# A change to a kernel

A Trainium2 kernel in raw Bass. Each change is traced through the code before it is run; then its result is given, and at the end why.

## The inputs

From the reference program:

~~~python
D_MODEL = 1024
BATCH = 1
SEQ = 1024
DEPTH = 1
DEC_BATCH = 8
DEC_SEQ = 1
PAST_LEN = 8192
PAGE_SIZE = 128
D_MIX = 2 * D_MODEL
D_SSD = D_MIX // 2
SSD_HEAD_DIM = 64
SSD_HEADS = D_SSD // SSD_HEAD_DIM
SSD_STATE = 128
SSD_GROUPS = 2
CONV_K = 4
SSD_CONV_DIM = D_SSD + 2 * SSD_GROUPS * SSD_STATE
D_MLSTM = D_MIX - D_SSD
MLSTM_HEADS = 4
MLSTM_DK = D_MLSTM // MLSTM_HEADS
MLSTM_DV = D_MLSTM // MLSTM_HEADS
CHUNK = 128
PEER_HEADS = 8
PEER_NKEYS = 128
PEER_EXPERTS = PEER_NKEYS * PEER_NKEYS
PEER_DKEY = 256
PEER_TOPK = 16
PEER_BLOCK = 256
ALPHA = (2.0 * DEPTH) ** 0.25
BETA = (8.0 * DEPTH) ** -0.25
LN_EPS = 1e-5
IN_SPLITS = (D_SSD, SSD_CONV_DIM, SSD_HEADS, D_MLSTM, D_MLSTM, D_MLSTM, MLSTM_HEADS, MLSTM_HEADS)
IN_COLS = sum(IN_SPLITS)
kernel_name = 'hybrid_ssd_mlstm_peer_step'
~~~

The reference program's inputs, by name, type and shape:

~~~text
x_prompt: float32 [1, 1024, 1024]
x_sample: float32 [8, 1, 1024]
state_ssd: float32 [1, 8, 16, 64, 128]
state_ssd_conv: float32 [1, 8, 3, 1536]
state_mlstm_c: float32 [1, 8, 4, 256, 256]
state_mlstm_n: float32 [1, 8, 4, 256]
state_mlstm_m: float32 [1, 8, 4]
state_mlstm_conv: float32 [1, 8, 3, 1024]
w_in: float32 [1, 1024, 5656]
conv_ssd_w: float32 [1, 4, 1536]
conv_ssd_b: float32 [1, 1536]
dt_bias: float32 [1, 16]
a_log: float32 [1, 16]
d_skip: float32 [1, 16]
ssd_norm_g: float32 [1, 1024]
conv_m_w: float32 [1, 4, 1024]
conv_m_b: float32 [1, 1024]
w_mq: float32 [1, 4, 256, 256]
w_mk: float32 [1, 4, 256, 256]
b_igate: float32 [1, 4]
b_fgate: float32 [1, 4]
mlstm_norm_g: float32 [1, 4, 256]
w_out: float32 [1, 2048, 1024]
ln1_g: float32 [1, 1024]
ln1_b: float32 [1, 1024]
peer_wq: float32 [1, 1024, 2048]
peer_keys: float32 [1, 8, 2, 128, 128]
peer_u: float32 [1, 16384, 1024]
peer_v: float32 [1, 16384, 1024]
ln2_g: float32 [1, 1024]
ln2_b: float32 [1, 1024]
~~~

## The kernel

This version passes the check below. Parts that the changes do not touch are left out, as marked.

~~~python
import concourse.bass as bass
from concourse import mybir
from concourse.alu_op_type import AluOpType as ALU
from contextlib import ExitStack
import numpy as np
P = 128
D = 1024
KD = D // P
SEQ = 1024
CH = 128
NCH = SEQ // CH
NSMP = 8
NTOK = SEQ + NSMP
NPAD = SEQ + CH
NH, HD, NST, NG = 16, 64, 128, 2
MH, DK = 4, 256
KT = DK // P
# ... lines 18 to 47 left out
def inner(eng, outer, n):
    if isinstance(outer, int):
# ... lines 50 to 53 left out
def free(eng, sem, value):
    if not isinstance(value, int) or value > 0:
        eng.wait_ge(sem, value)
def build(nc, a, o):
# ... lines 58 to 70 left out
    with top:
# ... lines 72 to 79 left out
        PB = top.enter_context(nc.psum_tensor("PB", [P, 8, 512], f32))
# ... lines 81 to 83 left out
        with ExitStack() as ctx:
            def sb(name, shape, dt=f32):
                return ctx.enter_context(nc.sbuf_tensor(name, shape, dt))
# ... lines 87 to 102 left out
            t3 = sb("t3", [MH, NTOK])
            mrun = sb("mrun", [MH, NTOK])
            nacs, bcs, wlog, mt = t1, t3, fr, t2[0:MH, :]
# ... lines 106 to 121 left out
            s_ch, s_cp = ([sem(f"chan_weights_{what}{i}") for i in range(2)] for what in ("high_part", "split"))
            s_th, s_tp = ([sem(f"tok_weights_{what}{i}") for i in range(2)] for what in ("high_part", "split"))
# ... lines 124 to 144 left out
            with nc.Block() as block:
# ... lines 146 to 231 left out
                def _(act):
                    for k in range(KD):
                        act.wait_ge(s_x[k % 4], 16 * (k // 4 + 1))
                        nc.scalar.copy(xh[:, k, :], xst[k % 4]).then_inc(s_xh, 1)
                    act.wait_ge(s_rw, 1)
                    for dst, lo in ((dtr, 0), (ir, 32), (fr, 64)):
                        last = nc.scalar.copy(dst[:, :].rearrange("p (a n) -> p a n", a=3), PB[lo:lo + dst.shape[0], 5:8, 0:TN])
# ... lines 239 to 243 left out
                    ch.link(nc.scalar.activation(t3[:, :], t3[:, :], ACT.Exp, scale=-1.0))
                    nc.scalar.activation(t1[:, :], t1[:, :], ACT.Ln, bias=1.0)
                    nc.scalar.activation(t3[:, :], t3[:, :], ACT.Ln, bias=1.0).then_inc(s_l1, 1)
                    act.wait_ge(s_z0, 1)
                    for i in steps(act, NCT // 2):
                        for q in range(2):
# ... lines 250 to 252 left out
                            nc.scalar.copy(xp[q][:, 3:3 + 2 * TN].rearrange("p (a n) -> p a n", a=2), PB[:, 3 * q:3 * q + 2, 0:TN])
                            nc.scalar.copy(xp[q][:, 3 + 2 * TN:3 + SEQ], PB[:, 3 * q + 2, 0:SEQ - 2 * TN])
                            nc.scalar.copy(xps[q][:, 3, :], PB[:, 3 * q + 2, SEQ - 2 * TN:TN]).then_inc(s_ev[q], 1)
# ... lines 256 to 262 left out
                            act.dma_start(cht_d[:, :, bass.ds(2 * i + q, 1), :].rearrange("c p a t -> p (c a) t"),
                                          cv[q][:, 0:SEQ].rearrange("p (c t) -> p c t", t=CH)).then_inc(s_st[q], 16)
                            act.dma_start(chs_d[:, bass.ds(2 * i + q, 1), :].rearrange("p a t -> p (a t)"), cv[q][:, SEQ:NTOK]).then_inc(s_st[q], 16)
# ... lines 266 to 272 left out
                    def w_store(i, q):
# ... lines 274 to 277 left out
                        nc.scalar.copy(wps[q], two(6)).then_inc(s_pe[q], 1)
                        act.wait_ge(s_pe[q], i + 1)
                        act.dma_start(wp_d[bass.ds(2 * i + q, 1), :, :, :].rearrange("a p k n -> p (a k) n"),
                                      wps[q].rearrange("p (k n) -> p k n", k=KD)).then_inc(s_ps[q], 16)
                    for third, func in enumerate((ACT.Silu, ACT.Copy, ACT.Sigmoid)):
                        for i in steps(act, (third + 1) * NTB // 6, third * NTB // 6):
                            for u in range(18):
# ... lines 285 to 290 left out
                                act.dma_start(tok_d[bass.ds(i, 1), t * CH:t * CH + n, q * TW:(q + 1) * TW].rearrange("a t n -> t (a n)"),
# ... lines 292 to 305 left out
                def _(pool):
# ... lines 307 to 311 left out
                    def split(parts, src, half, done, n):
                        pool.sem_inc(s_go, 1)
                        nc.gpsimd.tensor_copy(parts[0][:, :, :], src).then_inc(half, 1)
                        pool.wait_ge(half, n)
                        nc.gpsimd.tensor_tensor(parts[1][:, :, :], src, parts[0][:, :, :].bitcast(f32), ALU.subtract).then_inc(done, 1)
                    pool.wait_ge(s_wr, 16)
                    split(wrp, wrow, s_rh, s_rp, 1)
                    for i in steps(pool, NCT // 2):
                        for q in range(2):
                            pool.wait_ge(s_w[q], 16 * (i + 1))
                            free(pool, s_mm[q], i)
                            split(wch[q], wcr[q][:, :, :], s_ch[q], s_cp[q], i + 1)
                    for i in steps(pool, NTB // 2):
                        for q in range(2):
                            pool.wait_ge(s_tw[q], 16 * (i + 1))
                            free(pool, s_tm[(2, 5)[q]], 3 * i - 1 + q)
                            split(wtk[q], wtr[q][:, :, :], s_th[q], s_tp[q], i + 1)
                @block.vector
                def _(dve):
# ... lines 331 to 346 left out
                    nc.vector.scalar_tensor_tensor(t3[:, :], fr[:, :], -1.0, fr[:, :], ALU.mult, ALU.max).then_inc(s_abs, 1)
                    dve.wait_ge(s_l1, 1)
                    nc.vector.scalar_tensor_tensor(dtr[:, :], dtr[:, :], 0.0, t1[:, :], ALU.max, ALU.add)
                    ch.link(nc.vector.scalar_tensor_tensor(fr[:, :], fr[:, :], 0.0, t3[:, :], ALU.min, ALU.subtract))
# ... lines 351 to 397 left out
def build_scan(nc, a, o, ctx, sem, PB, ident, two, wo, s_wo, mt0, cht_d, chs_d, tok_d, rows_d, rows_s_d, bc_d, mixt_d):
    f32 = mybir.dt.float32
    ACT = mybir.ActivationFunctionType
    AX = mybir.AxisListType.X
    V, S, G, T = nc.vector, nc.scalar, nc.gpsimd, nc.tensor
    B = NSMP
    def sb(name, shape, dt=f32):
        return ctx.enter_context(nc.sbuf_tensor(name, shape, dt))
    def sb2(name, shape):
        return [sb(f"{name}{q}", shape) for q in range(2)]
    wmq, wmk = sb("wmq", [P, MH, KT, DK]), sb("wmk", [P, MH, KT, DK])
    rb = sb("rb", [P, R_DT, CH])
    vb0, cs0, st0, bb0 = sb("vb0", [P, D]), sb("cs0", [P, MH * KT, DK]), sb("st0", [P, 8, NST]), sb("bb0", [P, 4 * P])
    cht = sb("cht", [P, NCT, CH])
    qT, kT = sb("qT", [P, MH * KT, CH]), sb("kT", [P, MH * KT, CH])
# ... lines 413 to 415 left out
    def wide(ap, n):
        return ap.unsqueeze(2).to_broadcast([ap.shape[0], ap.shape[1], n])
    gs, gm, dsk = sb("gs", [P, D]), sb("gm", [P, D]), sb("dsk", [P, NH])
    maskp, onec = sb("maskp", [P, CH]), sb("onec", [P, 1])
    zo = sb("zo", [P, 4, 512])
    v1 = sb("v1", [P, MH, DK + 1])
# ... lines 422 to 425 left out
    e_de, e_ws = sb2("e_de", [P, NH]), sb2("e_ws", [P, MH])
    btok = sb("btok", [P, NG * NST])
    xtok, xdt, xdec, dx = (sb(n, [P, D]) for n in ("xtok", "xdt", "xdec", "dx"))
    kw = sb("kw", [P, D])
    hT, cst, nst = sb("hT", [P, D]), sb("cst", [P, MH * KT, DK + 1]), sb("nst", [P, MH * KT])
    ysb, yst, sq, og = (sb(n, [P, D]) for n in ("ysb", "yst", "sq", "og"))
    nx, num = sb("nx", [P, MH, DK + 1]), sb("num", [P, MH, DK + 1])
    den = sb("den", [P, 8])
    stt, mv, rs = sb("stt", [P, MH, 6]), sb("mv", [P, MH, 2]), sb("rs", [P, 5])
    mix, mixT = sb("mix", [P, 2 * D]), sb("mixT", [P, 16, CH])
    chs = sb("chs", [P, NCT, B])
    rsb = sb("rsb", [P, NROW, B])
    dts, dsc = sb("dts", [P, 8, B]), sb("dsc", [P, 8])
    scl = sb("scl", [P, 36, B])
    nas, wos, ks, dxt, qs = (scl[:, lo:hi, :] for lo, hi in ((0, 8), (8, 12), (12, 20), (20, 28), (28, 36)))
    wss = sb("wss", [P, MH, B])
    bcsb = sb("bcsb", [B, 4 * P])
    bb, st = [bb0, sb("bb1", [P, 4 * P])], [st0, sb("st1", [P, 8, NST])]
    cs, vb = [cs0, sb("cs1", [P, MH * KT, DK])], [vb0, sb("vb1", [P, D])]
# ... lines 445 to 450 stand in the diff
    s = {n: sem("scan_" + n) for n in (
        "w wqk setup mask rows ch rb v zo pe_a pe_b pe_bk act_k pe_kk pe_st pe_tr pe_y pe_ys pe_hn pe_ni pe_nx pe_c1 pe_c2 "
        "act_xt act_small act_l act_qk act_l2 act_mt act_nx dve_l pool_arg pool_xdec pool_dx pool_hs pool_og "
# ... lines 454 to 460 stand in the diff
    DVE_LINKS = 10
    def gate_y(ch, r, z, y):
        ch.link(V.tensor_tensor(y, y, z, ALU.mult))
        V.tensor_tensor_reduce(out=sq[0:r, :], in0=y, in1=y, scale=1.0 / D, scalar=EPS,
                               op0=ALU.mult, op1=ALU.add, accum_out=rs[0:r, 0:1])
    def masked_rows(dve, i):
        dve.wait_ge(s["rb"], 16 * (i + 1))
        if i == 0:
            dve.wait_ge(s["mask"], 2)
        free(dve, s["pe_ni"], i)
        V.tensor_tensor(L[:, :, :], rb[:, 0:NH + MH, :],
                        maskp[:, :].unsqueeze(1).to_broadcast([P, NH + MH, CH]), ALU.add).then_inc(s["dve_l"], 1)
    def head_out(dve, ch, r, em, n, y, num, qn, den, og):
        for h in range(MH):
            V.bn_stats(stt[0:r, h, :], num[:, h, 0:DK])
        ch.link_plain(V.scalar_tensor_tensor(den[:, 4:8], qn, -1.0, qn, ALU.mult, ALU.max))
        for h in range(MH):
            V.bn_aggr(mv[0:r, h, :], stt[0:r, h, :])
        ch.link(V.tensor_tensor(den[:, 4:8], den[:, 4:8], em, ALU.max))
        ch.link(V.reciprocal(den[:, 4:8], den[:, 4:8]))
        ch.link(V.tensor_tensor(den[:, 0:4], den[:, 4:8], den[:, 4:8], ALU.mult))
        ch.link(V.tensor_tensor(rs[0:r, 1:5], mv[0:r, :, 1], den[:, 0:4], ALU.mult))
# ... lines 483 to 486 left out
        ch.link(V.tensor_tensor(rs[0:r, 1:5], rs[0:r, 1:5], den[:, 4:8], ALU.mult))
        free(dve, s["pe_tr"], n)
        for h in range(MH):
            last = V.tensor_scalar(num[:, h, 0:DK], num[:, h, 0:DK],
# ... lines 491 to 494 left out
        V.tensor_tensor(heads(mix[0:r, D:2 * D], DK), num[:, :, 0:DK], heads(og, DK), ALU.mult).then_inc(s["dve_mix"], 1)
# ... lines 496 to 505 left out
    def mix_store(act, r, n):
# ... lines 507 to 510 left out
        for j in range(4):
            last = S.copy(mixT[:, 4 * j:4 * j + 4, 0:r], PB[:, 4 + j, :].rearrange("p (a n) -> p a n", n=CH)[:, :, 0:r])
# ... lines 513 to 515 left out
    def by_head(ap):
        return ap.rearrange("p (h k) b -> p h k b", k=KT)
    def groups(ap):
        return ap.rearrange("p (g r) n -> p g r n", g=NG)
    with nc.Block() as block:
        @block.sync
        def _(sp):
            for i, q in pairs():
# ... lines 524 to 538 left out
                for j in range(2):
                    sp.dma_start(v1[:, 2 * j:2 * j + 2, 0:DK], tok_d[2 + j, bass.ds(i * CH, CH), :].rearrange("t (h n) -> t h n", n=DK)).then_inc(s["v"], 16)
                if i == 0:
                    sp.wait_ge(ss["bcd"], 16)
                free(sp, s_out[q], 16 * (i - q))
                sp.dma_start(st[q][:, :, :], a["ssd_state"][bass.ds(i, 1)].rearrange("b (j p) n -> p (b j) n", p=P)).then_inc(s_in[q], 16)
                sp.dma_start(bb[q][:, :], bc_d[bass.ds(i, 1)].rearrange("b a n -> (b a n)").partition_broadcast(P)).then_inc(s_in[q], 16)
                sp.dma_start(cs[q][:, :, :], a["c_state"][bass.ds(i, 1)].rearrange("b (j p) v -> p (b j) v", p=P)).then_inc(s_in[q], 16)
                sp.dma_start(vb[q][:, :].rearrange("p (j n) -> p j n", j=2),
                             tok_d[2:4, bass.ds(i + SEQ, 1), :].rearrange("j b n -> (j b) n").partition_broadcast(P)).then_inc(s_in[q], 16)
                free(sp, s["dve_mix"], i)
                sp.sem_inc(s["passed"], 1)
                for j in (0, 4):
                    sp.dma_start(zo[:, j // 2:j // 2 + 2, :], tok_d[j:j + 2, bass.ds(i * CH, CH), :].rearrange("j t n -> t j n")).then_inc(s["zo"], 16)
# ... lines 553 to 557 left out
            sp.wait_ge(ss["outer"], NCH - 1)
# ... lines 559 to 564 left out
            for dst, j in ((z_s, 0), (o_s, 4)):
                sp.dma_start(dst.rearrange("p (j n) -> p j n", j=2),
                             tok_d[j:j + 2, SEQ:NTOK, :].rearrange("j t n -> t j n")).then_inc(ss["zo"], 16)
            sp.wait_ge(s["pe_ys"], NCH)
            sp.wait_ge(s_out[0], 16 * NCH)
            sp.wait_ge(ss["red"], NCH - 1)
            late_w_out(2)
            sp.wait_ge(s["pe_nx"], NCH)
            late_w_out(3)
            sp.wait_ge(s["pe_ni"], NCH)
            sp.wait_ge(s["stored"], 16)
            sp.dma_start(mt0[:, :, :], mixt_d[0, :, 0:12, :]).then_inc(s["mt0"], 16)
            sp.wait_ge(s["mt0"], 16)
            sp.wait_ge(s_wo[3], 16)
        @block.tensor
        def _(pe):
            def sample_start():
                pe.wait_ge(ss["ld"], 16 * 9)
                for g in range(4):
                    last = T.transpose(PB[0:B, 6, g * P:(g + 1) * P], chs[:, BT0 + g, :], ident[:, :])
                last.then_inc(ss["bct"], 1)
                for w, bank in ((wmq, 4), (wmk, 5)):
                    for h in range(MH):
                        for e in range(KT):
                            for k in range(KT):
                                last = T.matmul(PB[:, bank, (h * KT + e) * B:(h * KT + e + 1) * B], w[:, h, k, e * P:(e + 1) * P],
# ... lines 591 to 596 stand in the diff
                pe.wait_ge(s["rows"], 16 * (i + 1))
                pe.sem_inc(s["passed"], 1)
                T.transpose(PB[:, 2, 256:256 + NROW], rows[:, :], ident[0:NROW, 0:NROW])
                pe.wait_ge(s["ch"], 16 * (i + 1))
                for g in range(NG):
# ... lines 602 to 608 stand in the diff
                free(pe, s["dve_c2"], i)
                if i == 0:
                    pe.wait_ge(s["wqk"], 32)
                for w, b, done in ((wmk, 6, "pe_bk"), (wmq, 4, "pe_b")):
                    for h in range(MH):
                        for e in range(KT):
                            for k in range(KT):
                                last = T.matmul(two(b)[:, (h * KT + e) * CH:(h * KT + e + 1) * CH],
                                                w[:, h, k, e * P:(e + 1) * P], cht[:, UT0 + h * KT + k, :],
                                                start=k == 0, stop=k == KT - 1)
                    last.then_inc(s[done], 1)
                pe.wait_ge(s["act_k"], i + 1)
                pe.sem_inc(s["passed"], 1)
                for j in range(MH * KT):
                    last = T.transpose(two(0)[:, j * P:(j + 1) * P], kT[:, j, :], ident[:, :])
                last.then_inc(s["pe_kk"], 1)
                pe.wait_ge(s["act_qk"], i + 1)
                for h in range(MH):
                    for k in range(KT):
                        last = T.matmul(PB[:, 2, h * CH:(h + 1) * CH], kT[:, h * KT + k, :], qT[:, h * KT + k, :],
                                        start=k == 0, stop=k == KT - 1)
                last.then_inc(s["pe_st"], 1)
                if i == 0:
                    sample_start()
                else:
                    mix_transposes(pe, P, i - 1)
                pe.wait_ge(s["dve_mm"], i + 1)
                pe.wait_ge(s["dve_kw"], i + 1)
# ... lines 637 to 642 stand in the diff
                    last = T.matmul(PB[:, 4 + g, :], cht[:, CT0 + g, :], hT[:, g * 512:(g + 1) * 512], start=True, stop=True)
                last.then_inc(s["pe_ys"], 1)
                pe.wait_ge(s["pool_xdec"], i + 1)
                for g in range(NG):
# ... lines 647 to 653 stand in the diff
                last.then_inc(s["pe_nx"], 1)
                pe.wait_ge(s["dve_ys"], i + 1)
                pe.wait_ge(s["dve_h"], i + 1)
                pe.wait_ge(s["v"], 32 * (i + 1))
                for h in range(MH):
                    last = T.matmul(PB[:, 4 + h, 0:DK + 1], L[:, NH + h, :], v1[:, h, :], start=True, stop=True)
                last.then_inc(s["pe_ni"], 1)
                pe.wait_ge(s["act_nx"], i + 1)
                for j in range(4):
                    last = T.matmul(PB[:, j, 0:DK + 1], kw[:, j * P:(j + 1) * P], v1[:, j // KT, :], start=True, stop=True)
                last.then_inc(s["pe_c1"], 1)
                pe.wait_ge(s["dve_num"], i + 1)
# ... lines 666 to 681 stand in the diff
            for j in range(8):
                T.matmul(two(4)[0:B, j * P:(j + 1) * P], ysc[:, j, :], ident[:, :], start=True, stop=False)
                last = T.matmul(two(4)[0:B, j * P:(j + 1) * P], ych[:, j, :], ident[:, :], start=False, stop=True)
            last.then_inc(ss["den"], 1)
            def first_mix(j):
                if j % 4 == 0:
                    pe.wait_ge(s_wo[j // 4], 16)
# ... lines 689 to 694 stand in the diff
            mix_transposes(pe, P, NCH - 1)
            for j in range(3, 9):
                first_mix(j)
            pe.wait_ge(s["act_mt"], NCH)
            mix_transposes(pe, B, NCH)
            for j in range(9, 12):
                first_mix(j)
        @block.scalar
        def _(act):
            act.dma_start(chs[:, :, :], chs_d[:, :, :]).then_inc(ss["ld"], 16)
            act.dma_start(rsb[:, :, :], rows_s_d.partition_broadcast(P)).then_inc(ss["ld"], 16)
            for half in range(2):
                for dst, r in ((nas, R_NACS), (dts[:, :, :], R_DT)):
                    act.dma_start(dst[half * HD:(half + 1) * HD, :, :],
                                  rows_s_d[r:r + NH, :].rearrange("(j two) b -> two j b", two=2)[half].partition_broadcast(HD)).then_inc(ss["ld"], 16)
            act.dma_start(ns[:, :, :], a["n_state"]).then_inc(ss["ld"], 16)
            act.dma_start(dsc[:, :], a["d_skip_ch"]).then_inc(ss["ld"], 16)
            act.dma_start(e_ems[:, :], rows_s_d[R_MT:R_MT + MH, :].rearrange("h b -> b h"),
                          allow_slow_non_contiguous=True).then_inc(ss["ld"], 16)
            def sample_start():
                act.wait_ge(ss["ld"], 16 * 9)
                act.wait_ge(ss["bct"], 1)
                S.copy(bcsb[:, :], PB[0:B, 6, :]).then_inc(ss["bcc"], 1)
                act.wait_ge(ss["bcc"], 1)
                act.dma_start(bc_d.rearrange("b a n -> b (a n)"), bcsb[:, :]).then_inc(ss["bcd"], 16)
                S.activation(nas, nas, ACT.Exp, scale=-1.0)
                S.activation(wos, rsb[:, R_WLOG:R_WLOG + MH, :], ACT.Exp)
                S.activation(e_ems[:, :], e_ems[:, :], ACT.Exp, scale=-1.0)
                act.wait_ge(ss["arg"], 1)
                S.activation(wss[:, :, :], wss[:, :, :], ACT.Exp).then_inc(ss["exp"], 1)
# ... lines 725 to 730 stand in the diff
                    root(act, P, i - 1)
                act.wait_ge(s["pe_a"], i + 1)
                free(act, s["pe_hn"], i)
                free(act, s["pool_dx"], i)
                free(act, s["dve_xdt"], i)
                S.copy(cols[q][:, :], PB[:, 2, 256:256 + NROW])
                S.copy(btok[:, :], PB[:, 2, 0:256])
                S.copy(xtok[:, :], two(0)).then_inc(s["act_xt"], 1)
                act.wait_ge(s["act_xt"], i + 1)
                act.wait_ge(s["rb"], 16 * (i + 1))
                S.activation(e_ea[q][:, :], cols[q][:, R_NACS:R_NACS + NH], ACT.Exp, scale=-1.0)
                S.activation(e_wi[q][:, :], cols[q][:, R_WLOG:R_WLOG + MH], ACT.Exp)
                S.activation(e_em[q][:, :], cols[q][:, R_MT:R_MT + MH], ACT.Exp, scale=-1.0)
                S.activation(e_hd[q][:, :], rb[:, R_NACS:R_NACS + NH, CH - 1], ACT.Exp, scale=-1.0)
                S.activation(e_wo[q][:, :], rb[:, R_WLOG:R_WLOG + MH, CH - 1], ACT.Exp)
                act.wait_ge(s["pool_arg"], i + 1)
                S.activation(e_de[q][:, :], e_de[q][:, :], ACT.Exp)
                S.activation(e_ws[q][:, :], e_ws[q][:, :], ACT.Exp).then_inc(s["act_small"], 1)
                act.wait_ge(s["dve_l"], i + 1)
                for h in range(NH):
                    if h == 4:
                        act.wait_ge(s["pe_bk"], i + 1)
                        free(act, s["pe_st"], i)
                        S.activation(kT[:, :, :].rearrange("p a n -> p (a n)"), two(6), ACT.Copy, scale=DK ** -0.5).then_inc(s["act_k"], 1)
                    if h == 10:
                        act.wait_ge(s["pe_b"], i + 1)
                        free(act, s["pe_nx"], i)
                        S.copy(qT[:, :, :].rearrange("p a n -> p (a n)"), two(4)).then_inc(s["act_qk"], 1)
                    last = S.activation(L[:, h, :], L[:, h, :], ACT.Exp, scale=-1.0, bias=cols[q][:, R_NACS + h:R_NACS + h + 1])
                last.then_inc(s["act_l"], 1)
                for h in range(MH):
                    last = S.activation(L[:, NH + h, :], L[:, NH + h, :], ACT.Exp, scale=-1.0, bias=cols[q][:, R_G + h:R_G + h + 1])
                last.then_inc(s["act_l2"], 1)
                if i == 0:
                    sample_start()
                else:
                    mix_store(act, P, i - 1)
                act.wait_ge(ss["cur"], 1)
                act.wait_ge(s_in[q], 64 * ((i - q) // 2 + 1))
# ... lines 770 to 777 stand in the diff
                        j = h * KT + k
                        last = S.activation(t4[:, j, :], vb[q][:, h * DK:(h + 1) * DK], ACT.Copy, scale=scl[:, 12 + j, i:i + 1])
                last.then_inc(ss["outer"], 1)
                act.wait_ge(s["pe_nx"], i + 1)
                free(act, s["dve_num"], i)
                for h in range(MH):
                    last = S.activation(nx[:, h, :], PB[:, h, 0:DK + 1], ACT.Copy, scale=e_wi[q][:, h:h + 1])
# ... lines 785 to 796 stand in the diff
            act.wait_ge(s["pool_dx"], NCH)
            act.wait_ge(s["dve_xdt"], NCH)
            act.wait_ge(ss["num_out"], 64 * NCH)
            act.dma_start(num_s, num_d[:, :]).then_inc(ss["num_in"], 16)
            S.copy(den_s[:, 0:4], PB[0:B, 0, 0:4])
            S.copy(y_s, two(4)[0:B, :]).then_inc(ss["end"], 1)
            act.wait_ge(s["dve_c2"], NCH)
            S.copy(nst[:, :].unsqueeze(2), cst[:, :, DK:DK + 1]).then_inc(ss["nst"], 1)
            act.dma_start(o["p_ssd"], hT[:, :]).then_inc(s["outs"], 16)
            act.dma_start(o["p_c"], cst[:, :, 0:DK]).then_inc(s["outs"], 16)
            act.wait_ge(ss["nst"], 1)
            act.dma_start(o["p_n"], nst[:, :]).then_inc(s["outs"], 16)
            act.dma_start(o["s_n"], ns[:, :, :]).then_inc(s["outs"], 16)
            mix_store(act, P, NCH - 1)
            root(act, B, NCH)
            mix_store(act, B, NCH)
            act.wait_ge(s["outs"], 64)
            for q in range(2):
                act.wait_ge(s_out[q], 16 * B)
            act.wait_ge(s["stored"], 16 * (NCH + 1))
        @block.gpsimd
        def _(pool):
            G.memset(maskp[:, :], 0.0).then_inc(s["mask"], 1)
            pool.wait_ge(s["mask"], 1)
            G.affine_select(out=maskp[:, :], in_=maskp[:, :], compare_op=ALU.is_ge, fill=BIG,
                            base=0, pattern=[[1, CH]], channel_multiplier=-1).then_inc(s["mask"], 1)
            pool.wait_ge(s["mask"], 2)
            for i, q in pairs():
                pool.wait_ge(s["rb"], 16 * (i + 1))
                pool.wait_ge(s["act_xt"], i + 1)
                G.tensor_tensor(e_de[q][:, :], cols[q][:, R_NACS:R_NACS + NH], rb[:, R_NACS:R_NACS + NH, CH - 1], ALU.subtract)
                G.tensor_tensor(e_ws[q][:, :], cols[q][:, R_G:R_G + MH], rb[:, R_M:R_M + MH, CH - 1], ALU.subtract).then_inc(s["pool_arg"], 1)
# ... lines 829 to 837 stand in the diff
                pool.wait_ge(s["zo"], 32 * (i + 1))
                free(pool, s["dve_mix"], i)
                G.tensor_tensor(og[:, :], zo[:, 2:4, :].rearrange("p a n -> p (a n)"), gm[:, :], ALU.mult).then_inc(s["pool_og"], 1)
                pool.wait_ge(s["pe_ys"], i + 1)
                G.tensor_tensor(heads(hT[:, :], HD), heads(hT[:, :], HD), wide(e_hd[q][:, :], HD), ALU.mult).then_inc(s["pool_hs"], 1)
            pool.wait_ge(ss["zo"], 32)
            G.tensor_tensor(o_s, o_s, gm[0:B, :], ALU.mult).then_inc(s["pool_og"], 1)
        @block.vector
        def _(dve):
            V.memset(onec[:, :], 1.0)
            V.memset(hT[:, :], 0.0)
            V.memset(cst[:, :, :], 0.0)
            V.memset(v1[:, :, DK:DK + 1], 1.0).then_inc(s["setup"], 1)
            dve.wait_ge(s["setup"], 1)
            cp = Chain(dve, c_p, 0, s["passed"])
            def sample_start():
                dve.wait_ge(ss["ld"], 16 * 9)
                V.tensor_tensor(wss[:, :, :], rsb[:, R_G:R_G + MH, :], rsb[:, R_M:R_M + MH, :], ALU.subtract).then_inc(ss["arg"], 1)
                V.tensor_tensor(dxt, dts[:, :, :], chs[:, 0:8, :], ALU.mult)
                V.tensor_tensor(ysc[:, :, :], chs[:, 0:8, :], wide(dsc[:, :], B), ALU.mult)
                dve.wait_ge(ss["exp"], 1)
                dve.wait_ge(ss["qkc"], 1)
                cp.link(V.tensor_tensor(by_head(ks), by_head(ks), wss[:, :, :].unsqueeze(2).to_broadcast([P, MH, KT, B]), ALU.mult))
                cp.link(V.tensor_tensor(by_head(ns[:, :, :]), by_head(ns[:, :, :]), wos.unsqueeze(2).to_broadcast([P, MH, KT, B]), ALU.mult))
# ... lines 862 to 867 stand in the diff
                ch = Chain(dve, c_d, DVE_LINKS * i, s["passed"])
                dve.wait_ge(s["act_xt"], i + 1)
                free(dve, s["pe_y"], i)
                free(dve, s["pool_xdec"], i)
                V.tensor_tensor(heads(xdt[:, :], HD), heads(xtok[:, :], HD), wide(cols[q][:, R_DT:R_DT + NH], HD), ALU.mult).then_inc(s["dve_xdt"], 1)
                dve.wait_ge(s["act_small"], i + 1)
                dve.wait_ge(s["pe_kk"], i + 1)
                V.tensor_tensor(heads(kw[:, :], DK), heads(two(0), DK), wide(e_ws[q][:, :], DK), ALU.mult).then_inc(s["dve_kw"], 1)
                dve.wait_ge(s["act_l"], i + 1)
                for g in range(NG):
                    last = V.tensor_tensor(L[:, g * 8:g * 8 + 8, :], L[:, g * 8:g * 8 + 8, :],
                                           PB[:, 3, g * CH:(g + 1) * CH].unsqueeze(1).to_broadcast([P, 8, CH]), ALU.mult)
                last.then_inc(s["dve_mm"], 1)
                dve.wait_ge(s["act_l2"], i + 1)
                dve.wait_ge(s["pe_st"], i + 1)
# ... lines 883 to 888 stand in the diff
                ch.link(V.tensor_tensor(groups(t3[:, :, :]), bcq[:, 0].unsqueeze(2).to_broadcast(over),
                                        groups(scl[:, 20:28, i:i + 1]).to_broadcast(over), ALU.mult))
                dve.wait_ge(s["pe_y"], i + 1)
                dve.wait_ge(s["pool_dx"], i + 1)
                V.tensor_tensor(ysb[:, :], two(0), dx[:, :], ALU.add).then_inc(s["dve_y"], 1)
                dve.wait_ge(s["pe_ys"], i + 1)
                V.tensor_tensor(heads(yst[:, :], HD), heads(two(4), HD), wide(e_ea[q][:, :], HD), ALU.mult).then_inc(s["dve_ys"], 1)
                dve.wait_ge(s["pool_hs"], i + 1)
                dve.wait_ge(s["pe_hn"], i + 1)
                V.tensor_tensor(hT[:, :], hT[:, :], two(6), ALU.add).then_inc(s["dve_h"], 1)
                dve.wait_ge(s["dve_ys"], i + 1)
# ... lines 900 to 911 stand in the diff
                for half, done in ((0, "c1"), (1, "c2")):
                    dve.wait_ge(s["pe_" + done], i + 1)
                    for h in (2 * half, 2 * half + 1):
                        last = V.scalar_tensor_tensor(cst[:, 2 * h:2 * h + 2, :], cst[:, 2 * h:2 * h + 2, :], e_wo[q][:, h:h + 1],
# ... lines 916 to 923 stand in the diff
            dve.wait_ge(s["dve_mix"], NCH)
            dve.wait_ge(ss["end"], 1)
            dve.wait_ge(ss["zo"], 32)
            gate_y(cp, B, z_s, y_s)
            dve.wait_ge(ss["num_in"], 16)
            head_out(dve, cp, B, e_ems[:, :], NCH, y_s, heads(num_s, DK), den_s[:, 0:4], den_s[:, :], o_s)
            dve.wait_ge(s["stored"], 16 * NCH)
            V.memset(mixT[:, :, :], 0.0).then_inc(s["pad"], 1)
def build_peer(nc, a, o, L_):
    f32, f32r, u32 = mybir.dt.float32, mybir.dt.float32r, mybir.dt.uint32
    ACT = mybir.ActivationFunctionType
    X = mybir.AxisListType.X
    PB, ident, two, sem, wo, s_wo = (L_[k] for k in ("PB", "ident", "two", "sem", "wo", "s_wo"))
    mixt_d, wp_d = (L_[k] for k in ("mixt_d", "wp_d"))
    V, S, T = nc.vector, nc.scalar, nc.tensor
    GATHERED, DENSE, SAMPLE = 5, (5, 6, 7), 8
    ORDER = (0, 1, 5, 6, 2, 7, 3, 4, 8)
    PICK = {t: p for p, t in enumerate(ORDER)}
    NP = len(ORDER)
# ... lines 943 to 980 left out
    with ExitStack() as ctx:
        def sb(name, shape, dt=f32):
            return ctx.enter_context(nc.sbuf_tensor(name, shape, dt))
# ... lines 984 to 1050 left out
        s = {n: sem("pk_" + n) for n in (
            "xr gl1 gl2 mixg stt var sq mulg x1 x1c x1st x1t x1tc xtst sco scc hf top0 exp0 pick pkst "
            "iota iou passed ix0 dot gelu gate diag pv ax acc0 ysum yvar ysq ymul y stored "
            "pkl pkt pkc oh gmm gev xdl xdh xdlo ut utc utl g1 hgs ws g2 x1dl tr trc sgel gz go").split()}
# ... lines 1055 to 1071 left out
        with nc.Block() as block:
# ... lines 1073 to 1246 left out
            def _(pool):
                nc.gpsimd.iota(iou, [[1, P]], 0, 0).then_inc(s["iou"], 1)
                pool.wait_ge(s["iou"], 1)
                def gather(buf, table, index, done):
                    pool.indirect_dma_start(out=buf, out_offset=None, in_=a[table],
                                            in_offset=bass.IndirectOffsetOnAxis(ap=index, axis=0)).then_inc(done, 16)
# ... lines 1253 to 1300 left out
            def _(dve):
# ... lines 1302 to 1349 left out
                def pick(p, part, step):
# ... lines 1351 to 1365 left out
                    if step == 0:
# ... lines 1367 to 1369 left out
                        for lo, i0, ni, nj in ((0, 0, 2, 16), (32, 2, 2, 8), (48, 4, 4, 4), (64, 8, 8, 2)):
                            last = V.tensor_tensor(sums[:, :, lo:lo + ni * nj].rearrange("p h (x y) -> p h x y", x=ni),
                                                   pairs_of[:, :, 0, i0:i0 + ni].unsqueeze(3).to_broadcast([P, nh, ni, nj]),
                                                   pairs_of[:, :, 1, 0:nj].unsqueeze(2).to_broadcast([P, nh, ni, nj]), ALU.add)
# ... lines 1374 to 1383 left out
                    if step == 0:
                        V.tensor_tensor(gt, topv[:, hs, :], topv[:, hs, 0:1].to_broadcast([P, nh, TOPK]), ALU.subtract).then_inc(s["top0"], 1)
                        ch.link(V.tensor_scalar(pa[:, hs, :], pos[:, hs, :], 4, None, ALU.logical_shift_right))
                        ch.link(V.tensor_scalar(pa[:, hs, :], pa[:, hs, :], 1, 1, ALU.max, ALU.subtract))
                        ch.link(V.tensor_tensor(pa[:, hs, :], ones4[:, :].unsqueeze(1).to_broadcast([P, nh, TOPK]), pa[:, hs, :], ALU.logical_shift_right))
# ... lines 1389 to 1391 left out
                    elif step < 3:
                        n = step - 1
                        eqh = here.rearrange("p (g k) -> p g k", k=TOPK)
                        ch.link(V.tensor_tensor(eqh, paf[n][:, hs, :].rearrange("p h k -> p (h k)").unsqueeze(2).to_broadcast([P, nh * TOPK, TOPK]),
                                                (io if n else starts[:, :]).unsqueeze(1).to_broadcast([P, nh * TOPK, TOPK]), ALU.is_equal if n else ALU.is_ge))
                        q4 = eqh.rearrange("p (h k) x -> p h k x", h=nh)
                        by = idx_of[:, :, 1, :] if n else steps1[:, :, :]
                        ch.link(V.tensor_tensor(q4, q4, by.unsqueeze(2).to_broadcast([P, nh, TOPK, TOPK]), ALU.mult))
                        ch.link(V.tensor_reduce(res[:, n, hs, :].rearrange("p h k -> p (h k)"), eqh, X, ALU.add))
                    else:
# ... lines 1402 to 1410 left out
                        last = V.tensor_tensor(gt, gt, sg[:, hs].unsqueeze(2).to_broadcast([P, nh, TOPK]), ALU.mult)
# ... lines 1412 to 1441 left out
                def one_hots(q):
# ... lines 1443 to 1448 left out
                    V.tensor_tensor(ohb[:, q % 2, :, :], iof[:, :].unsqueeze(1).to_broadcast([P, 4, P]),
                                    it[:, d, 1, t0:t0 + 4].unsqueeze(2).to_broadcast([P, 4, P]), ALU.is_equal).then_inc(s["oh"], 1)
# ... lines 1451 to 1594 left out
            def _(act):
                def evac_scores(p, n):
# ... lines 1597 to 1599 left out
                    S.copy(work[:, n * 512:(n + 1) * 512], PB[:, 4 + n, :]).then_inc(s["scc"], 1)
# ... lines 1601 to 1606 left out
                def evac_x1(p):
# ... lines 1608 to 1611 left out
                    S.copy(x1T[:, :, :].rearrange("p k t -> p (k t)"), two(6)).then_inc(s["x1tc"], 1)
                def exp(p, part):
# ... lines 1614 to 1623 left out
                def evac_gates(q):
# ... lines 1625 to 1629 left out
                    S.copy(stag[:, g % 2, :, t0:t0 + 4].rearrange("p b t -> p t b"),
# ... lines 1631 to 1634 left out
                def evac_ut(b, x):
# ... lines 1636 to 1641 left out
                    S.copy(uts[:, b % 2, 0, 4 * x:4 * x + 4, :].rearrange("p k e -> p (k e)"), PB[:, 7, :]).then_inc(s["utc"], 1)
# ... lines 1643 to 1650 left out
                exp(0, 0)
                for t in range(SLOTS):
# ... lines 1653 to 1682 left out
                    if t in (5, 12, 20):
                        exp(0, (5, 12, 20).index(t) + 1)
                    if t in (6, 8):
                        evac_scores(0, t // 2 - 1)
                    if 1 <= q < NP and at in (13, 31):
                        exp(q, at // 31)
# ... lines 1689 to 1693 left out
                    if t in (244, 245, 246):
                        d = t - 244
                        act.wait_ge(s["pkt"], d + 1)
                        S.copy(it[:, d, :, :].rearrange("p a n -> p (a n)"), PB[:, 2 + d % 2, 0:3 * HK]).then_inc(s["pkc"], 1)
# ... lines 1698 to 1700 left out
                    if t == 284:
                        act.wait_ge(s["xdl"], 16 * ND)
                        S.copy(xds[:, 0, :, :], xraw[:, :, :]).then_inc(s["xdh"], 1)
# ... lines 1704 to 1731 left out
            def _(pe):
# ... lines 1733 to 1803 left out
                for t in range(SD):
                    q, at = background(t)
                    for v in v_rows(t):
                        if v < PE_ROWS and v % 2:
# ... lines 1808 to 1813 left out
                            for x in range(2):
                                for g in range(2):
                                    last = T.matmul(PB[64 * g:64 * g + 64, x, :], dg[:, n % 2, g, :], vbf[:, (v0 + g) % NB, x * 512:(x + 1) * 512],
                                                    start=v0 % CH == 0, stop=v + 1 == min((c + 1) * CH, PE_ROWS), tile_position=(0, 64 * g))
# ... lines 1818 to 1889 left out
def kernel(x_prompt, x_sample, state_ssd, state_ssd_conv, state_mlstm_c, state_mlstm_n, state_mlstm_m,
# ... lines 1891 to 1898 left out
    z, xbc, dtw, um, vm, om, iw, fw = np.split(w, cols[:-1], axis=1)
# ... lines 1900 to 1911 left out
    arrays = {
# ... lines 1913 to 1918 left out
        "n_state": np.asarray(state_mlstm_n[0]).reshape(NSMP, MH * KT, P).transpose(2, 1, 0),
        "ssd_state": np.asarray(state_ssd[0]).reshape(NSMP, NH * HD, NST),
        "c_state": np.asarray(state_mlstm_c[0]).reshape(NSMP, MH * DK, DK),
# ... lines 1922 to 1924 left out
        "w_mq": np.asarray(w_mq[0]).reshape(MH, KT, P, DK).transpose(2, 0, 1, 3),
        "w_mk": np.asarray(w_mk[0]).reshape(MH, KT, P, DK).transpose(2, 0, 1, 3),
# ... lines 1927 to 1933 left out
    outs = {"y": (NTOK, D), "conv_p": (NCT, P, 3), "conv_s": (NCT, P, 3, NSMP), "p_ssd": (P, D),
            "p_c": (P, MH * KT, DK), "p_n": (P, MH * KT), "p_m": (MH, 1), "s_ssd": (NSMP, NH * HD, NST),
            "s_c": (NSMP, MH * DK, DK), "s_n": (P, MH * KT, NSMP), "s_m": (MH, NSMP)}
# ... lines 1937 to 1950 left out
    return (
        r["y"][None, 0:SEQ], r["y"][SEQ:NTOK, None],
        r["p_ssd"].T.reshape(1, 1, NH, HD, NST), conv_p[None, None, :, 0:nx],
        r["p_c"].transpose(1, 0, 2).reshape(1, 1, MH, DK, DK), r["p_n"].T.reshape(1, 1, MH, DK),
        r["p_m"].reshape(1, 1, MH), conv_p[None, None, :, nx:],
        r["s_ssd"].reshape(1, NSMP, NH, HD, NST), conv_q[None, :, :, 0:nx],
        r["s_c"].reshape(1, NSMP, MH, DK, DK), r["s_n"].transpose(2, 1, 0).reshape(1, NSMP, MH, DK),
        r["s_m"].T.reshape(1, NSMP, MH), conv_q[None, :, :, nx:],
    )
~~~

## The check

Each version is built for the chip and then run in the instruction-level simulator with its race detector on. The run must end, and the outputs must be finite and agree with the reference within bounds. A version can fail by a data race, a semaphore race, a deadlock, NaN or inf, wrong values, a read of memory that it has not written, or a refusal by the build. The simulator fills memory that was never written with NaN and refuses most reads of bytes that still belong to an earlier tile. The race detector takes semaphore waits and drains, with what follows from them, as order. Queue order serves between TensorE's matmuls and transposes, except in the row-tile case below; on another engine it does not order a compute instruction's write after an earlier compute instruction's read, whatever the distance. It also counts as data races, when nothing orders them, two engines on one PSUM bank and 32-partition quadrant, reads included; two matmuls from different row tiles of one tiling mode into one bank and quadrant; and two Pool instructions in which different Q7 cores both read or both write the same 16 partitions, the cores being counted from each operand's start partition. A wait on an engine's compute instruction covers its earlier compute instructions. Most reads of SBUF or PSUM bytes last written under another tensor's name are refused, padding included.

## Change 1, to the kernel above

~~~diff
--- before.py
+++ after.py
@@ -445,6 +445,7 @@
     t3, t4 = sb("t3s", [P, 8, NST]), sb("t4s", [P, MH * KT, DK])
     ns, pr, red = sb("ns", [P, 8, B]), sb("pr", [P, 8, B]), sb("red", [P, 8])
     ysc, ych = sb("ysc", [P, 8, B]), sb("ych", [P, 8, B])
+    nrow = sb("nrow", [P, DK])
     e_ems, den_s = sb("e_ems", [B, MH]), sb("den_s", [B, 8])
     z_s, o_s, y_s, num_s = dx[0:B, :], xdt[0:B, :], xtok[0:B, :], yst[0:B, :]
     num_d = nc.dram_tensor("num_d", (B, D), f32).ap()
@@ -454,7 +455,7 @@
         "dve_xdt dve_kw dve_mm dve_att dve_y dve_ys dve_h dve_num dve_var act_ln act_rs dve_c1 dve_c2 dve_mix "
         "outs stored passed pad mt0").split()}
     ss = {n: sem("smp_" + n) for n in (
-        "ld zo bct bcc bcd qk qkc exp arg nst cur decay outer st_new red c_new num numc num_out num_in den end").split()}
+        "ld zo bct bcc bcd qk qkc exp arg nst cur decay outer st_new red c_new summed num numc num_out num_in den end").split()}
     s_in = [sem(f"smp_states_loaded{q}") for q in range(2)]
     s_out = [sem(f"smp_states_stored{q}") for q in range(2)]
     c_d, c_p = sem("dve_chain_scan"), sem("dve_chain_smp")
@@ -591,6 +592,14 @@
                                                 chs[:, UT0 + h * KT + k, :], start=k == 0, stop=k == KT - 1)
                 last.then_inc(ss["qk"], 1)
                 pe.wait_ge(ss["qkc"], 1)
+            def sample_num(n):
+                pe.wait_ge(ss["c_new"], n + 1)
+                for e in range(2):
+                    for k in range(KT):
+                        for h in range(MH):
+                            last = T.matmul(PB[32 * h:32 * h + B, 2, e * P:(e + 1) * P], qs[:, h * KT + k, :],
+                                            cs[n % 2][:, h * KT + k, e * P:(e + 1) * P], start=k == 0, stop=k == KT - 1, tile_position=(0, 32 * h))
+                last.then_inc(ss["num"], 1)
             pe.wait_ge(s["setup"], 1)
             for i, q in pairs():
                 free(pe, s["dve_c1"], i)
@@ -602,7 +611,6 @@
                     T.transpose(PB[:, 2, g * NST:(g + 1) * NST], cht[:, BT0 + g, :], ident[:, :])
                 for g in range(NG):
                     T.matmul(PB[:, 3, g * CH:(g + 1) * CH], cht[:, BT0 + g, :], cht[:, CT0 + g, :], start=True, stop=True)
-                free(pe, ss["numc"], i)
                 for j in range(8):
                     last = T.transpose(two(0)[:, j * P:(j + 1) * P], cht[:, j, :], ident[:, :])
                 last.then_inc(s["pe_a"], 1)
@@ -637,6 +645,9 @@
                 for h in range(NH):
                     last = T.matmul(two(0)[:, h * HD:(h + 1) * HD], L[:, h, :], xdt[:, h * HD:(h + 1) * HD], start=True, stop=True)
                 last.then_inc(s["pe_y"], 1)
+                pe.wait_ge(s["dve_att"], i + 1)
+                if i:
+                    sample_num(i - 1)
                 free(pe, s["act_mt"], i)
                 free(pe, s["dve_h"], i)
                 for g in range(NG):
@@ -647,7 +658,7 @@
                     last = T.matmul(PB[:, 6 + g, :], btok[:, g * NST:(g + 1) * NST], xdec[:, g * 512:(g + 1) * 512], start=True, stop=True)
                 last.then_inc(s["pe_hn"], 1)
                 pe.wait_ge(s["dve_y"], i + 1)
-                pe.wait_ge(s["dve_att"], i + 1)
+                free(pe, ss["numc"], i)
                 for h in range(MH):
                     for k in range(KT):
                         last = T.matmul(PB[:, h, 0:DK + 1], qT[:, h * KT + k, :], cst[:, h * KT + k, :], start=k == 0, stop=k == KT - 1)
@@ -666,16 +677,10 @@
                 for j in range(4, 8):
                     last = T.matmul(PB[:, j, 0:DK + 1], kw[:, j * P:(j + 1) * P], v1[:, j // KT, :], start=True, stop=True)
                 last.then_inc(s["pe_c2"], 1)
-                pe.wait_ge(ss["c_new"], i + 1)
-                pe.wait_ge(s["dve_c1"], i + 1)
-                for e in range(2):
-                    for k in range(KT):
-                        for h in range(MH):
-                            last = T.matmul(PB[32 * h:32 * h + B, e, 0:P], qs[:, h * KT + k, :],
-                                            cs[q][:, h * KT + k, e * P:(e + 1) * P], start=k == 0, stop=k == KT - 1, tile_position=(0, 32 * h))
-                last.then_inc(ss["num"], 1)
-            pe.wait_ge(ss["numc"], NCH)
+            pe.wait_ge(s["dve_c1"], NCH)
+            sample_num(NCH - 1)
             pe.wait_ge(s["dve_c2"], NCH)
+            pe.wait_ge(ss["summed"], NCH)
             for h in range(MH):
                 for k in range(KT):
                     T.matmul(PB[0:B, 0, h:h + 1], pr[:, h * KT + k, :], onec[:, :], start=k == 0, stop=k == KT - 1)
@@ -689,6 +694,7 @@
                 for h in range(2):
                     T.matmul(PB[:, 2 + h, :], mt0[:, j, :], wo[:, j, h * 512:(h + 1) * 512], start=j == 0, stop=False)
             pe.wait_ge(s["mt0"], 16)
+            pe.wait_ge(ss["numc"], NCH)
             for j in range(3):
                 first_mix(j)
             pe.wait_ge(ss["end"], 1)
@@ -725,6 +731,14 @@
                 act.wait_ge(ss["qk"], 1)
                 S.copy(qs.rearrange("p a b -> p (a b)"), PB[:, 4, 0:64])
                 S.activation(ks.rearrange("p a b -> p (a b)"), PB[:, 5, 0:64], ACT.Copy, scale=DK ** -0.5).then_inc(ss["qkc"], 1)
+            def sample_out(n):
+                act.wait_ge(ss["num"], n + 1)
+                free(act, ss["num_out"], 64 * n)
+                S.copy(nrow[:, :], PB[:, 2, 0:DK]).then_inc(ss["numc"], 1)
+                act.wait_ge(ss["numc"], n + 1)
+                for h in range(MH):
+                    act.dma_start(num_d[n:n + 1, h * DK:(h + 1) * DK], nrow[32 * h + n:32 * h + n + 1, :]).then_inc(ss["num_out"], 16)
+                act.dma_start(o["s_c"][bass.ds(n, 1)].rearrange("b (j p) v -> p (b j) v", p=P), cs[n % 2][:, :, :]).then_inc(s_out[n % 2], 16)
             act.wait_ge(s["setup"], 1)
             for i, q in pairs():
                 if i:
@@ -770,8 +784,9 @@
                 for j in range(8):
                     last = S.activation(st[q][:, j, :], st[q][:, j, :], ACT.Copy, scale=scl[:, j, i:i + 1])
                 last.then_inc(ss["decay"], 1)
+                if i:
+                    sample_out(i - 1)
                 free(act, ss["c_new"], i)
-                free(act, ss["num_out"], 64 * i)
                 for h in range(MH):
                     S.activation(cs[q][:, 2 * h:2 * h + 2, :], cs[q][:, 2 * h:2 * h + 2, :], ACT.Copy, scale=scl[:, 8 + h, i:i + 1])
                     for k in range(KT):
@@ -785,12 +800,7 @@
                 last.then_inc(s["act_nx"], 1)
                 act.wait_ge(ss["st_new"], i + 1)
                 act.dma_start(o["s_ssd"][bass.ds(i, 1)].rearrange("b (j p) n -> p (b j) n", p=P), st[q][:, :, :]).then_inc(s_out[q], 16)
-                act.wait_ge(ss["num"], i + 1)
-                S.copy(t4[:, 0, :].rearrange("p (e n) -> p e n", e=2), PB[:, 0:2, 0:P]).then_inc(ss["numc"], 1)
-                act.wait_ge(ss["numc"], i + 1)
-                for h in range(MH):
-                    act.dma_start(num_d[i:i + 1, h * DK:(h + 1) * DK], t4[32 * h + i:32 * h + i + 1, 0, :]).then_inc(ss["num_out"], 16)
-                act.dma_start(o["s_c"][bass.ds(i, 1)].rearrange("b (j p) v -> p (b j) v", p=P), cs[q][:, :, :]).then_inc(s_out[q], 16)
+            sample_out(NCH - 1)
             root(act, P, NCH - 1)
             act.wait_ge(ss["den"], 1)
             act.wait_ge(s["dve_num"], NCH)
@@ -829,9 +839,9 @@
                 if i == 0:
                     pool.wait_ge(s["w"], 48)
                     pool.wait_ge(s["setup"], 1)
+                pool.wait_ge(s["dve_xdt"], i + 1)
                 free(pool, s["dve_y"], i)
                 G.tensor_tensor(heads(dx[:, :], HD), heads(xtok[:, :], HD), wide(dsk[:, :], HD), ALU.mult).then_inc(s["pool_dx"], 1)
-                pool.wait_ge(s["dve_xdt"], i + 1)
                 pool.wait_ge(s["act_small"], i + 1)
                 free(pool, s["pe_hn"], i)
                 G.tensor_tensor(heads(xdec[:, :], HD), heads(xdt[:, :], HD), wide(e_de[q][:, :], HD), ALU.mult).then_inc(s["pool_xdec"], 1)
@@ -862,6 +872,11 @@
                 cp.link(V.tensor_tensor(ns[:, :, :], ns[:, :, :], ks, ALU.add))
                 V.tensor_tensor(pr[:, :, :], ns[:, :, :], qs, ALU.mult).then_inc(ss["cur"], 1)
                 dve.wait_ge(ss["cur"], 1)
+            def sample_end(n):
+                dve.wait_ge(ss["outer"], n + 1)
+                V.tensor_tensor(cs[n % 2][:, :, :], cs[n % 2][:, :, :], t4[:, :, :], ALU.add).then_inc(ss["c_new"], 1)
+                dve.wait_ge(ss["red"], n + 1)
+                V.tensor_reduce(ych[:, :, bass.ds(n, 1)].rearrange("p a b -> p (a b)"), t3[:, :, :], AX, ALU.add).then_inc(ss["summed"], 1)
             z = zo[:, 0:2, :].rearrange("p a n -> p (a n)")
             masked_rows(dve, 0)
             for i, q in pairs():
@@ -883,6 +898,9 @@
                 V.tensor_tensor(L[:, NH:NH + MH, :], L[:, NH:NH + MH, :], heads(PB[:, 2, :], CH), ALU.mult).then_inc(s["dve_att"], 1)
                 if i == 0:
                     sample_start()
+                if i:
+                    sample_end(i - 1)
+                    dve.wait_ge(ss["summed"], i)
                 dve.wait_ge(s_in[q], 64 * ((i - q) // 2 + 1))
                 bcq = bb[q][:, :].rearrange("p (c g n) -> p c g n", c=2, g=NG)
                 over = [P, NG, 4, NST]
@@ -900,12 +918,6 @@
                 ch.link(V.tensor_tensor(ysb[:, :], ysb[:, :], yst[:, :], ALU.add))
                 dve.wait_ge(s["zo"], 32 * (i + 1))
                 gate_y(ch, P, z, ysb[:, :])
-                dve.wait_ge(ss["decay"], i + 1)
-                V.tensor_tensor(st[q][:, :, :], st[q][:, :, :], t3[:, :, :], ALU.add).then_inc(ss["st_new"], 1)
-                dve.wait_ge(ss["st_new"], i + 1)
-                V.tensor_tensor(groups(t3[:, :, :]), groups(st[q][:, :, :]), bcq[:, 1].unsqueeze(2).to_broadcast(over), ALU.mult).then_inc(ss["red"], 1)
-                dve.wait_ge(ss["outer"], i + 1)
-                V.tensor_tensor(cs[q][:, :, :], cs[q][:, :, :], t4[:, :, :], ALU.add).then_inc(ss["c_new"], 1)
                 dve.wait_ge(s["pe_ni"], i + 1)
                 dve.wait_ge(s["act_nx"], i + 1)
                 V.tensor_tensor(num[:, :, :], PB[:, 4:8, 0:DK + 1], nx[:, :, :], ALU.add).then_inc(s["dve_num"], 1)
@@ -916,8 +928,12 @@
                                                       PB[:, 2 * h:2 * h + 2, 0:DK + 1], ALU.mult, ALU.add)
                     last.then_inc(s["dve_" + done], 1)
                     if half == 0:
-                        dve.wait_ge(ss["red"], i + 1)
-                        V.tensor_reduce(ych[:, :, bass.ds(i, 1)].rearrange("p a b -> p (a b)"), t3[:, :, :], AX, ALU.add)
+                        dve.wait_ge(ss["decay"], i + 1)
+                        V.tensor_tensor(st[q][:, :, :], st[q][:, :, :], t3[:, :, :], ALU.add).then_inc(ss["st_new"], 1)
+                        dve.wait_ge(ss["st_new"], i + 1)
+                        V.tensor_tensor(groups(t3[:, :, :]), groups(st[q][:, :, :]), bcq[:, 1].unsqueeze(2).to_broadcast(over), ALU.mult).then_inc(ss["red"], 1)
+                if i == NCH - 1:
+                    sample_end(i)
                 dve.wait_ge(s["dve_num"], i + 1)
                 head_out(dve, ch, P, e_em[q][:, :], i, ysb[:, :], num[:, :, :], num[:, :, DK], den[:, :], og[:, :])
                 assert ch.n == DVE_LINKS, ch.n
~~~

### Trace

1. The diff in order.
   - New SBUF `nrow` [P,256], 1024 bytes per partition, and new semaphore `summed`.
   - PE: `sample_num(n)` writes bank 2, columns 0:256, in place of banks 0 and 1, and reads `cs[n % 2]`. It runs in trip n+1 after `dve_att`. The `numc` wait moves from before `two(0)` to before the `pe_nx` matmuls. The old tail block goes. After the loop come `dve_c1`, `sample_num(7)`, `dve_c2`, `summed`, and `numc` before `first_mix`.
   - ACT: `sample_out(n)` copies bank 2 to `nrow` and issues four `num_d` stores and one `s_c` store. It runs in trip n+1, with the last one after the loop.
   - Pool: the `dve_xdt` wait moves before the `dx` product.
   - DVE: `sample_end(n)` adds `t4` into `cs` and reduces `t3`. It runs in trip n+1, or at the end of trip 7. The `st_new` and `red` operations move between the c1 and c2 halves.

2. Does the one-trip lag close a cycle?
   - Trip 0: ACT issues `decay`=1, skips `sample_out`, issues `outer`=1, passes `pe_nx`, issues `act_nx`, then waits `st_new`>=1. DVE raises that after `pe_c1`=1, and PE needs only `act_nx`=1 for it, which ACT has already issued.
   - Trip 1: DVE after `dve_att`=2 runs `sample_end(0)`, where `outer`=1 and `red`=1 exist, giving `c_new`=1 and `summed`=1. PE after `pe_y` and `dve_att` passes `c_new`>=1 and gives `num`=1. ACT after `decay` takes it and gives `numc`=1. PE waits that before `pe_nx`, and ACT waits `pe_nx` only later.
   - Trip 4 repeats this with `c_new`=4, `num`=4, `numc`=4.
   - Trip 7: `sample_end(7)` stands before `head_out`, so `c_new`=8 does not depend on ACT's later `root(act, P, 7)`. PE gives `num`=8, and ACT's post-loop `sample_out(7)` follows.
   No cycle appears.

3. Can SP starve the loop? State loads for trip i wait `s_out[q]` >= 16*(i-q). At i=2 this is 32, the two stores of sample 0. The second is issued in ACT trip 1, before anything needs sample 2. At i=6, 96 covers samples 0, 2 and 4, and `sample_out(4)` belongs to trip 5. Sample 6 adds nothing before its own load, so no store of a later sample can meet the wait. The final 128 on each parity is reached.

4. Is a reloaded state buffer still being read? `s_c(n)` is issued after `num`=n+1, which follows `c_new`=n+1. DVE's `red(n)` and `st_new(n)` precede `c_new(n)` in DVE order, and a completion wait covers them. Thus reads of `bb`, `st`, `vb` and PE's reads of `cs` all precede the reload. The late weight load after `s_out[0]`>=128 and `red`>=7 has the same cover for sample 6. The unseen body of `late_w_out` gives no new name.

5. Bank 2 is the main new placement.
   - Before `sample_num(i-1)`, the `pe_st` result there is read by DVE into `dve_att`=i+1, which PE waits. ACT's earlier `cols` and `btok` copies precede `act_xt`, which DVE waited before that.
   - After it, PE writes banks 4 to 7 and then waits `numc`>=i before touching banks 0 to 3. Meanwhile DVE reads `two(0)`, `two(4)` and `two(6)`, never bank 2.
   - At the start of trip i, `dve_c1`>=i covers DVE's reads of banks 0 to 3, and the `numc` wait of trip i-1 covers the older copy.
   - After the loop `dve_c1`>=8 precedes `sample_num(7)`. The `den` matmuls use banks 0, 4 and 5 while ACT may read bank 2. `first_mix`, which writes banks 2 and 3, waits `numc`>=8.
   No collision is found.

6. Do both e halves survive in one bank? In each quadrant the order is e0 k0 start, e0 k1, e1 k0 start, e1 k1. The second start clears bits, not data, per the Trainium skill's PSUM page, and the e0 group is already complete. The four heads use separate column tiles and quadrants, with one full-height row tile. The outputs start at 0, 32, 64 and 96, matching `tile_position`.

7. Does the full-partition copy read unwritten PSUM? `PB[:, 2, 0:DK]` includes partitions outside 32h..32h+7. The same trip's `pe_st` wrote every partition for columns 0:512, so they are finite. For trip 7 after the loop, `pe_nx` and `pe_c1` wrote columns 0:257. Row 32h+n holds sample n, and columns e*128 form the head's 256 values, so `num_d[n]` is right. `nrow` is rewritten only after `num_out`>=64*n. Its DMA reads follow `numc`>=n+1.

8. DVE scratch: `t3(i)` is rewritten only after `summed`>=i, which ends the reduction of sample i-1. Within a trip the chained product precedes `st_new`, and the `red` write waits `st_new`. Reduction 7 waits `red`>=8. `t4` is rewritten by ACT after `c_new`>=i. Writes of `num` in trip i follow the `dve_ys` wait, which covers the prior trip's reads. The removed `st_new` wait also covered `gate_y`; now `dve_num`>=i+1 before `head_out` covers it. No `ch.link` moved in or out, so the count stays 10. PE reads `ych` after `summed`>=8.

9. Pool waiting `dve_xdt` before `dx`: DVE's `xdt` waits `act_xt`, `pe_y` and the previous `pool_xdec`, never this `dx`. There is no cycle, and both waits still precede `xdec`.

10. Space: printed scan tensors total roughly 145 KB, plus about 60 KB for the leading group, taking the omitted row constants at about 24 and 40. The +1024 bytes appear to stay under 208 KiB, but the exact total cannot be formed because declarations are left out. Operands are legal: ACT reads PSUM into SBUF, and DMA reads SBUF only.

11. Forecast: no fault is met. The riskiest new access is ACT's bank 2 copy beside PE's next bank 0 to 3 writes, closed by `free(pe, ss["numc"], i)` before `pe_nx`, and by the `numc` wait before `first_mix`. The residual risk is the unformed space total and omitted lines. A pass is expected.

Verdict before the run: it passes the check (chance of passing: 88 in 100).

### Result

The version passed the check. It also gave the right result on a Trainium2 chip.

## Why change 1 passed

A near version failed with a data race:

~~~text
PsumBankConflict: PSUM bank conflict (core 0): PE WRITE(PB) and the earlier Activation READ(PB) both use PSUM bank 2, partitions 0-31, and nothing orders them: the earlier instruction is Activation instruction #1003 and engine PE is only synchronized with Activation instructions through #1001.
Prior Instruction I-5004 : ACT TensorCopy wait:S[smp_num_out]>=448 out=[dt.float32@nrow_set:[[256, 128], [1, 256]]] in=[dt.float32@PB_set+1024:[[4096, 128], [1, 256]]]  update:S[smp_numc]++1
[cut]
~~~

From that version to this one:

~~~diff
--- before.py
+++ after.py
@@ -695,4 +695,5 @@
                     T.matmul(PB[:, 2 + h, :], mt0[:, j, :], wo[:, j, h * 512:(h + 1) * 512], start=j == 0, stop=False)
             pe.wait_ge(s["mt0"], 16)
+            pe.wait_ge(ss["numc"], NCH)
             for j in range(3):
                 first_mix(j)
~~~

The place most easily broken is after the loop. `sample_out(NCH - 1)` copies bank 2 with `S.copy(nrow[:, :], PB[:, 2, 0:DK])`, and `first_mix` soon writes `PB[:, 2 + h, :]`, banks 2 and 3. The passing code puts `pe.wait_ge(ss["numc"], NCH)` before the first three calls.

The near version lacks only that line. Its message names the copy waiting `smp_num_out`>=448 = 64*7, so sample 7, with nothing ordering PE's write of bank 2 after it. The PE instruction is not named; it is likely the first `first_mix` matmul. PE's remaining waits there do not cover the copy. `mt0` comes from SP, whose printed waits on stores reach sample 6 at the latest, through `s_out[0]`; on the odd parity they reach only sample 5. `dve_c2` and `summed` come from DVE, which does not wait for this copy. `ss["end"]` would cover it but comes after three calls.

Inside the loop, `free(pe, ss["numc"], i)` before the `pe_nx` matmuls does the same job, and `dve_att` guards bank 2 before `sample_num(i - 1)`.

The rule is in the check and in the Trainium skill's PSUM page: two engines on one bank and quadrant need order, whatever the addresses. The message applies it to bank 2, partitions 0-31.

The trace in hindsight. Step 5 decided it: it named `first_mix` on banks 2 and 3 and the closing wait, the same pair the near version's run points to.

Step 2 is false in "PE needs only `act_nx`=1 for it": `pe_c1` also stands behind `dve_ys`, `dve_h` and `v` at 32. In trip 0 those do not depend on the moved sample work, so no cycle follows there.

Step 8 calls the `st_new` wait removed. It is moved between the c1 and c2 halves, and from there it still covers `gate_y` before `head_out`, so the conclusion stands.

Step 10's "roughly 145 KB, plus about 60 KB" is a guess over left-out declarations; the build's success settles the space doubt. Step 4 leaned on the left-out body of `late_w_out`, which the pass also settles for the checker. The counts 32, 96, 128 and 64*n recount correctly.

To carry over. When a PSUM evacuation is delayed by a trip or moved to another bank, find the next writer of that bank after the loop as well as inside it, and check that a wait reaching the last copy stands before it.
